# A change to a kernel

A Trainium2 kernel in raw Bass. Each change is traced through the code before it is run; then its result is given, and at the end why.

## The inputs

From the reference program:

~~~python
D_MODEL = 1024
BATCH = 1
SEQ = 256
DEPTH = 2
N_MOD = 6
EPS = 1e-6
SSM_EXPAND = 2
SSM_D_INNER = SSM_EXPAND * D_MODEL
SSM_HEAD_DIM = 64
SSM_HEADS = SSM_D_INNER // SSM_HEAD_DIM
SSM_GROUPS = 4
SSM_STATE = 128
SSM_CONV = 4
SSM_CHUNK = 128
SSM_CONV_DIM = SSM_D_INNER + 2 * SSM_GROUPS * SSM_STATE
ATT_HEAD_DIM = 64
ATT_KV_HEADS = D_MODEL // ATT_HEAD_DIM
ATT_PATTERNS = ((128, 1), (512, 4), (2048, 16))
ATT_GROUPS = len(ATT_PATTERNS)
ATT_Q_HEADS = ATT_GROUPS * ATT_KV_HEADS
ATT_WIDTH = ATT_KV_HEADS * ATT_HEAD_DIM
REL_BUCKETS = 32
REL_MAX_DIST = 2048
HY_SIZES = (SSM_D_INNER, SSM_CONV_DIM, SSM_HEADS, ATT_Q_HEADS * ATT_HEAD_DIM, ATT_WIDTH, ATT_WIDTH)
HY_SPLITS = tuple(int(v) for v in np.cumsum(HY_SIZES)[:-1])
HY_IN_DIM = sum(HY_SIZES)
HY_OUT_DIM = SSM_D_INNER + ATT_WIDTH
CONV_WIDTH = 31
FFN_HIDDEN = -(-8 * D_MODEL // (3 * 256)) * 256
N_EVEN = (DEPTH + 1) // 2
N_ODD = DEPTH // 2
GRID_W = 64
CTX_LEN = 256
N_MIXERS = 2
NORM_EPS = 1e-6
def setup_inputs(seed=0):
    out = dict(first_inputs(seed))
    for name, value in second_inputs(seed + 1).items():
        if name != "x":
            out[name + "_2"] = value
    return out
def setup_inputs(seed=0):
    import zlib
    import numpy as np
    out = dict(_drawn_inputs(seed))
    spreads = {}
    factors = {'hy_conv_b': 8.0,
     'hy_d_skip': 3.451,
     'hy_ssm_norm_g': 4.3,
     'rel_table': 8.0,
     'cv_b_pw1': 8.0,
     'cv_b_dw': 7.63,
     'cv_ln_g': 4.998,
     'cv_ln_b': 8.0,
     'cv_b_pw2': 8.0,
     'norm_g_2': 3.548,
     'rwkv_w1_2': 8.0,
     'rwkv_w2_2': 8.0,
     'rwkv_a0_2': 8.0,
     'rwkv_k_k_2': 3.28,
     'rwkv_k_a_2': 3.434,
     'rwkv_lnx_g_2': 7.622,
     'rwkv_lnx_b_2': 8.0,
     'mla_q_norm_g_2': 8.0,
     'mla_w_qb_2': 3.243,
     'mla_kv_norm_g_2': 8.0}
    for name, (base, spread) in spreads.items():
        noise = np.random.default_rng([zlib.crc32(name.encode()), seed]).standard_normal(out[name].shape)
        drawn = base * np.exp(spread * noise) if base else spread * noise
        out[name] = __import__('jax').numpy.asarray(drawn.astype(out[name].dtype))
    for name, factor in factors.items():
        out[name] = (out[name] * factor).astype(out[name].dtype)
    return out
~~~

## The kernel

This version passes the check below. Parts that the changes do not touch are left out, as marked.

~~~python
import math
from contextlib import ExitStack
import numpy as np
import concourse.bass as bass
from concourse import mybir
F32 = mybir.dt.float32
U8 = mybir.dt.uint8
I32 = mybir.dt.int32
ACT = mybir.ActivationFunctionType
ALU = mybir.AluOpType
AX = mybir.AxisListType.X
P = 128
D = 1024
T = 256
KT = D // P
RING = 4
# ... lines 17 to 22 left out
ST_Z, ST_XS, ST_B, ST_C, ST_Q, ST_K, ST_V = 0, 16, 32, 36, 40, 64, 72
# ... lines 24 to 37 left out
_SLOTS = [("mod0", 4), ("hyin", 20), ("hyout", 6), ("up0", 11), ("down0", 6), ("pw1", 4), ("pw2", 2),
          ("up1", 11), ("down1", 6), ("mlain", 4), ("mlab", 3),
          ("mlaout", 2)]
FIRST = {}
NSLOTS = 0
for _name, _n in _SLOTS:
    FIRST[_name] = NSLOTS
# ... lines 45 to 52 left out
    def __init__(self, eng, sem, done=0):
        self.eng, self.sem, self.done, self.n = eng, sem, done, 0
# ... lines 55 to 62 left out
def wait_slot(k, eng, n, turn=0):
    eng.wait_ge(k.slot_landed[n % RING], turn * 16 + 16 * (n // RING + 1))
def load_ahead(k, sp, first, count):
    def one(n, turn):
        sp.wait_ge(k.slot_used, turn * RING + (n + 1))
        sp.dma_start(k.ring[:, n % RING, :], k.stream[turn * RING + (n + RING)]).then_inc(
            k.slot_landed[n % RING], 16)
    count = min(count, NSLOTS - RING - first)
    turns = count // RING
    if turns > 1:
        with sp.Fori(0, turns) as t:
            for j in range(RING):
                one(first + j, t)
        for j in range(turns * RING, count):
            one(first + j, 0)
    else:
        for j in range(count):
            one(first + j, 0)
def ring_tile(k, n, kt, col, width=P):
    return k.ring[:, n % RING, kt * 512 + col:kt * 512 + col + width]
def row(k, name, i=0, n=1):
# ... lines 84 to 87 left out
def stage_setup(nc, k, a, cvec):
    with ExitStack() as ctx:
# ... lines 90 to 93 left out
        def _(sp):
            sp.dma_start(cvec, a["cvec"][:, 0:D].to_broadcast([P, D])).then_inc(landed, 16)
# ... lines 96 to 107 left out
def stage_mod(nc, k, first, vec, out, bias):
    with ExitStack() as ctx:
        block = ctx.enter_context(nc.Block())
        @block.sync
        def _(sp):
            load_ahead(k, sp, first, RING)
            sp.wait_ge(k.x_landed, 16)
        @block.vector
        def _(dve):
            for j in range(RING):
                wait_slot(k, dve, first + j)
                w = k.ring[:, (first + j) % RING, :]
                for q in range(4):
                    c = 4 * j + q
                    wt = w[:, q * D:(q + 1) * D]
                    ins = mod_tile(nc, wt, wt, vec, out[:, c:c + 1], bias[:, c:c + 1])
                ins.then_inc(k.slot_used, 1)
# ... lines 125 to 192 left out
def slot_products(k, pe, n, turn, rhs, outs, kts=range(KT), start=True, stop=True, width=P):
    wait_slot(k, pe, n, turn)
    for i, out in enumerate(outs):
        for kt in kts:
            mm = pe.matmul(out, ring_tile(k, n, kt, i * P), rhs[kt], start=start and kt == kts[0],
# ... lines 198 to 201 left out
def stage_hyin(nc, k, h, y, a, dtok, vec, table):
    first = FIRST["hyin"]
    mod_w = k.ctx[:].rearrange("p i t -> p (i t)")
    HALVES = [(n, n + 1) if n < NPIECE else (0, 0) for n in range(NFIRST)]
    with ExitStack() as ctx:
# ... lines 207 to 212 left out
        def sem(name):
            return ctx.enter_context(nc.semaphore(name))
# ... lines 215 to 221 left out
        def place(n):
            return ST_XS + 4 * n if n < 6 else ST_Z + 4 * (n - 6)
# ... lines 224 to 226 left out
        def _(sp):
# ... lines 228 to 231 left out
            load_ahead(k, sp, first, NFIRST)
            sp.wait_ge(bias_masked, 1)
            sp.dma_start(table.ap(), flat[:]).then_inc(bias_kept, 16)
# ... lines 235 to 242 left out
        def _(pe):
# ... lines 244 to 252 left out
            for n in range(NFIRST):
# ... lines 254 to 258 left out
                slot_products(k, pe, first + n, 0, rhs, outs).then_inc(k.slot_used, 1)
        @block.vector
        def _(dve):
# ... lines 262 to 266 left out
            def half_slot(n):
                dve.wait_ge(mod_landed, 16 * (n + 1))
                for q in range(2):
                    c = 16 + 2 * n + q
                    wt = mod_w[:, q * D:(q + 1) * D]
                    ins = mod_tile(nc, wt, wt, vec, k.mod[:, c:c + 1], row(k, "adab0", c))
                ins.then_inc(mod_half, 1)
            def convolve(p):
                dve.wait_ge(stored_act, p // 2 + 1)
                dve.wait_ge(stored_dve, p // 2 + 1)
                for tap in range(4):
                    for e in range(2):
                        i = 2 * p + e
                        src = y[:, i + ST_XS, :]
# ... lines 281 to 293 left out
            for n in range(NFIRST):
# ... lines 295 to 298 left out
                dve.wait_ge(k.slot_used, first + n + 1)
# ... lines 300 to 302 left out
        def _(act):
            for n in range(NFIRST):
                for p in turns(n):
                    for e in range(2):
                        act.wait_ge(conv_summed, 2 * p + e + 1)
                        nc.scalar.activation(y[:, 2 * p + e + ST_XS, :], acc[:, e, :], ACT.Silu).then_inc(conv_stored, 1)
                act.wait_ge(k.slot_used, first + n + 1)
# ... lines 310 to 312 left out
def stage_ssm(nc, k, a, h, y, dtok, vec, table, bias_landed):
    first = FIRST["hyin"] + NFIRST
    NT = 40
    with ExitStack() as ctx:
        def sb(name, shape):
            return ctx.enter_context(nc.sbuf_tensor("ssd_" + name, shape, F32))
        def sem(name):
            return ctx.enter_context(nc.semaphore("ssd_" + name))
# ... lines 321 to 323 left out
        cvec = sb("cvec", [P, D])
# ... lines 325 to 351 left out
        def group(g):
            hv = hd[:].rearrange("p r (c h) -> p r c h", c=2)[:, :, :, 8 * g:8 * g + 8]
            return y[:, g + ST_B, :], y[:, g + ST_C, :], y[:, 4 * g + ST_XS:4 * g + ST_XS + 4, :], hv
        @block.sync
        def _(sp):
            sp.dma_start(hrow[:], a["headrow"].rearrange("p (r h) -> p r h", r=2)).then_inc(landed, 16)
            load_ahead(k, sp, first, NT // 4)
            sp.wait_ge(gated, 4)
            for i in range(3):
                load_bias(sp, y, table, bias_landed, i)
# ... lines 362 to 368 left out
        def _(pe):
            def project(t):
# ... lines 371 to 375 left out
                for kt in range(KT):
                    mm = pe.matmul(k.psum[6 + pair % 2][:, (t % 2) * T:(t % 2 + 1) * T],
                                   ring_tile(k, n, kt, (t % 4) * P), h[:, kt, :], start=(kt == 0), stop=(kt == KT - 1))
                if t % 4 == 1:
                    mm.then_inc(half_up, 1)
                if t % 4 == 3:
                    mm.then_inc(k.slot_used, 1)
# ... lines 383 to 458 left out
        def _(dve):
# ... lines 460 to 462 left out
            def mod_piece(n):
                dve.wait_ge(mod_landed, 16 * (n - NPIECE + 1))
                dve.wait_ge(cvec_kept, 1)
                for q in range(2):
                    c = 16 + 2 * n + q
                    wt = mod_w[:, q * D:(q + 1) * D]
                    ins = mod_tile(nc, wt, wt, cvec[:], k.mod[:, c:c + 1], row(k, "adab0", c))
# ... lines 470 to 494 left out
            for g in range(4):
# ... lines 496 to 525 left out
                for c in range(2):
                    dve.wait_ge(y_up, g * 2 + (c + 1))
                    for i in range(4):
                        ins = nc.vector.scalar_tensor_tensor(
                            y[:, g * 4 + ST_XS + i, c * P:(c + 1) * P], xs[:, i, c * P:(c + 1) * P],
# ... lines 531 to 536 left out
                own = y[:, ST_XS + 4 * g:ST_XS + 4 * g + 4, :]
# ... lines 538 to 543 left out
            for i in range(16):
                nc.vector.scalar_tensor_tensor(y[:, ST_XS + i, :], y[:, ST_XS + i, :], row(k, "ssmg", i), rstd, ALU.mult,
                                               ALU.mult)
            for n in range(NPIECE + 4, 16):
                mod_piece(n)
        @block.scalar
        def _(act):
            def store(t):
                if t % 2 == 0:
                    return
                pair = t // 2
                if pair % 2 == 0:
                    act.wait_ge(half_up, pair // 2 + 1)
                else:
                    act.wait_ge(k.slot_used, first + pair // 2 + 1)
                at = ST_Q + 2 * pair
                if at == ST_V:
                    act.wait_ge(cvec_kept, 1)
                dst = y[:, at:at + 2, :] if at < ST_K else y[:, at:at + 2, ::-1]
                nc.scalar.copy(dst, k.psum[6 + pair % 2].rearrange("p (i t) -> p i t", i=2)).then_inc(stored, 1)
            act.wait_ge(landed, 16)
            nc.scalar.activation(w[:, AROW, 0:HEADS], hrow[:, 1, :], ACT.Exp).then_inc(done, 1)
            act.wait_ge(dt_step, 2)
            nc.scalar.activation(w[:, EXPD, :], w[:, ABS, :], ACT.Exp, scale=-1.0).then_inc(done, 1)
            act.wait_ge(dt_step, 3)
            nc.scalar.activation(w[:, LOG1, :], w[:, ONEP, :], ACT.Ln).then_inc(done, 1)
            for q in range(4):
                ins = nc.scalar.activation(y[:, 4 * q:4 * q + 4, :], y[:, 4 * q:4 * q + 4, :], ACT.Silu)
            ins.then_inc(z_ready, 1)
            store(1)
            store(3)
            act.wait_ge(dt_step, 13)
            nc.scalar.activation(w[:, EXPD, :], w[:, BACK, :], ACT.Exp).then_inc(done, 1)
            def decay(g, b):
                act.wait_ge(masked, g * 4 + (b + 1))
                nc.scalar.activation(seg[:, b, :, :], seg[:, b, :, :], ACT.Exp).then_inc(decayed, 1)
                if b >= 2:
                    if g:
                        act.wait_ge(y_up, 2 * g)
                    nc.scalar.activation(cdec[:, b - 2, :, :].rearrange("p h l -> p (h l)"),
                                         k.psum[4 + b % 2][:], ACT.Exp).then_inc(rowed, 1)
            for g in range(4):
                t = 4 + 5 * g
                decay(g, 0)
                decay(g, 1)
                store(t)
                decay(g, 2)
                decay(g, 3)
                store(t + 1)
                act.wait_ge(states_up, g + 1)
                if g:
                    act.wait_ge(y_up, 2 * g)
                nc.scalar.copy(state[:], k.psum[3][:]).then_inc(state_down, 1)
                for i in range(2, 5):
                    store(t + i)
            for g in range(4):
                store(24 + g)
                act.wait_ge(gated, g + 1)
                if g == 0:
                    act.wait_ge(y_up, 8)
                if g >= 2:
                    act.wait_ge(sq_summed, g - 1)
                nc.scalar.activation(squares[:, g % 2, :], y[:, ST_XS + 4 * g:ST_XS + 4 * g + 4, :].rearrange(
                    "p i t -> p (i t)"), ACT.Square).then_inc(squared, 1)
            act.wait_ge(normed, 1)
            nc.scalar.activation(rstd, rstd, ACT.Sqrt).then_inc(rooted, 1)
            for t in range(28, NT):
                store(t)
def bias_tiles(y):
    return [y[:, lo:lo + 6, :].rearrange("p (e g) v -> p e g v", e=2) for lo in (0, 6, ST_B)]
def load_bias(sp, y, table, landed, i):
    for e in range(2):
# ... lines 616 to 623 stand in the diff
        def sem(name):
            return ctx.enter_context(nc.semaphore("att_" + name))
        bias = bias_tiles(y)
        prob = sb("prob", [P, 2, 2, 3, NQ])
        diag = sb("diag", [P, 2, 2, 2, P])
        ptok = sb("ptok", [P, 2, 2, NQ])
        vtok = y[:, ST_V:ST_V + NPAIR, :].rearrange("p i (c v) -> p i c v", c=2)
        stat = sb("stat", [P, NPAIR, 2, 6])
        late_scored, early_scored, late_biased, early_biased = (sem(n) for n in (
            "late_scored", "early_scored", "late_biased", "early_biased"))
# ... lines 634 to 649 stand in the diff
                for g in range(3):
                    for e in range(2):
                        mm = pe.matmul(k.psum[2 * e + g // 2][:, (g % 2) * T:(g % 2 + 1) * T],
                                       y[rows(e), ST_Q + 8 * g + i, P:T], y[rows(e), ST_K + i, :], start=True,
                                       stop=True)
                mm.then_inc(late_scored, 1)
            def early_scores(i):
                if not i:
                    pe.wait_ge(v_down, 2)
                for g in range(3):
                    for e in range(2):
                        mm = pe.matmul(k.psum[4 + e][:, g * P:(g + 1) * P], y[rows(e), ST_Q + 8 * g + i, 0:P],
                                       y[rows(e), ST_K + i, P:T], start=True, stop=True)
                mm.then_inc(early_scored, 1)
            def turn_v(bank):
                for c in range(4):
                    mm = pe.transpose(k.psum[bank][:, c * P:(c + 1) * P],
                                      y[:, ST_V + 2 * (bank - 4) + c // 2, (c % 2) * P:(c % 2 + 1) * P], ident)
                mm.then_inc(v_up, 1)
            def turn(i):
                for e in range(2):
                    pe.wait_ge(normed, 2 * i + e + 1)
                    if not i:
                        pe.wait_ge(v_down, 3 + e)
                    if i:
                        pe.wait_ge(p_down, 2 * i + e - 1)
                    for c in range(3):
                        for g in range(3):
                            mm = pe.matmul(k.psum[6 + e][:, c * P:(c + 1) * P],
                                           prob[:, i % 2, e, g, c * P:(c + 1) * P], diag[:, i % 2, e, c // 2, :],
                                           start=(g == 0), stop=(g == 2))
                    mm.then_inc(turned, 1)
            def values(i):
                pe.wait_ge(p_down, 2 * i + 2)
                for bank, at, kb, first, last in ((4, 2, 1, True, True), (5, 0, 0, True, False),
                                                  (5, 1, 1, False, True)):
                    for e in range(2):
                        mm = pe.matmul(k.psum[bank][rows(e), NQ:512], vtok[:, i, kb, 64 * e:64 * e + 64],
                                       ptok[:, i % 2, e, at * P:(at + 1) * P], start=first, stop=last,
                                       skip_group_check=True)
                mm.then_inc(o_up, 1)
            for i in range(NPAIR + 2):
                if i < NPAIR:
                    late_scores(i)
# ... lines 694 to 699 stand in the diff
                    pe.wait_ge(o_down, i - 2)
                if i >= 2:
# ... lines 702 to 707 stand in the diff
        def _(dve):
            s = Steps(dve, step)
            def biased(i, e, late):
                if late:
                    dve.wait_ge(late_scored, i + 1)
                    src = k.banks[:, 1024 * e:1024 * e + 3 * T].rearrange("p (g v) -> p g v", g=3)
                    dst, lo, n = prob[:, i % 2, e, :, 0:T], 0, T
                else:
                    dve.wait_ge(early_scored, i + 1)
                    src = k.psum[4 + e][:, 0:NQ].rearrange("p (g v) -> p g v", g=3)
                    dst, lo, n = prob[:, i % 2, e, :, T:NQ], 1, P
                nc.vector.tensor_tensor_reduce(dst, src, bias[i % 3][:, e, :, 0:n], -0.125, 3e38, ALU.add, ALU.min,
                                               stat[:, i, e, lo:lo + 1]).then_inc(
                                                   late_biased if late else early_biased, 1)
            def norm(i):
                for e in range(2):
                    dve.wait_ge(exped, 4 * i + 2 * e + 2)
                    s(nc.vector.reciprocal(stat[:, i, e, 4:6], stat[:, i, e, 2:4]))
                    if i >= 2:
                        dve.wait_ge(turned, 2 * (i - 2) + e + 1)
                    nc.vector.tensor_scalar(diag[:, i % 2, e, 0, :], ident, stat[:, i, e, 4:5], None, ALU.mult)
                    nc.vector.tensor_scalar(diag[:, i % 2, e, 1, :], ident, stat[:, i, e, 5:6], None,
                                            ALU.mult).then_inc(normed, 1)
            def output(i):
                dve.wait_ge(o_up, i + 1)
                nc.vector.tensor_copy(y[:, ST_Q + i, 0:P], k.psum[4][:, NQ:512])
                nc.vector.tensor_copy(y[:, ST_Q + i, P:T], k.psum[5][:, NQ:512]).then_inc(o_down, 1)
            for i in range(NPAIR + 2):
                if i < NPAIR:
                    dve.wait_ge(bias_landed[i % 3], 96 * (i // 3 + 1))
                    if i >= 2:
                        dve.wait_ge(turned, 2 * (i - 1))
                    for late in (True, False):
                        for e in range(2):
                            biased(i, e, late)
                if 2 <= i < NPAIR:
# ... lines 744 to 749 stand in the diff
        def _(act):
            def exps(i):
                for e in range(2):
                    for late in (True, False):
                        lo, n0, n1 = (0, 0, T) if late else (1, T, NQ)
                        act.wait_ge(late_biased if late else early_biased, 2 * i + e + 1)
                        p = prob[:, i % 2, e, :, n0:n1]
                        nc.scalar.activation(p, p, ACT.Exp, bias=stat[:, i, e, lo:lo + 1], scale=-1.0,
                                             accum_out=stat[:, i, e, 2 + lo:3 + lo]).then_inc(exped, 1)
            def probs(i):
                for e in range(2):
                    act.wait_ge(turned, 2 * i + e + 1)
                    if i >= 2:
                        act.wait_ge(o_up, i - 1)
                    nc.scalar.copy(ptok[:, i % 2, e, :], k.psum[6 + e][:, 0:NQ]).then_inc(p_down, 1)
            for bank in range(4, 8):
                act.wait_ge(v_up, bank - 3)
                nc.scalar.copy(vtok[:, 2 * (bank - 4):2 * (bank - 3), :, :].rearrange("p i c v -> p (i c v)"),
                               k.psum[bank]).then_inc(v_down, 1)
            for i in range(NPAIR + 1):
                if i < NPAIR:
                    exps(i)
                if i >= 1:
                    probs(i - 1)
def stage_out(nc, k, first, rhs, gain, ahead=RING):
    groups = 2
    per = -(-len(rhs) // KT)
    with ExitStack() as ctx:
        done = ctx.enter_context(nc.semaphore("out_done"))
        block = ctx.enter_context(nc.Block())
        @block.sync
        def _(sp):
            load_ahead(k, sp, first, groups * per - RING + ahead)
        @block.tensor
        def _(pe):
            n = first
            for grp in range(groups):
                for part in range(per):
                    kts = range(min(KT, len(rhs) - part * KT))
                    wait_slot(k, pe, n)
                    for i in range(4):
                        for kt in kts:
                            mm = pe.matmul(k.psum[grp * 4 + i][:, 0:T], ring_tile(k, n, kt, i * P),
                                           rhs[part * KT + kt], start=(part == 0 and kt == 0),
                                           stop=(part == per - 1 and kt == kts[-1]))
                    mm.then_inc(k.slot_used, 1)
                    n += 1
        @block.vector
        def _(dve):
            for grp in range(groups):
                dve.wait_ge(k.slot_used, first + (grp + 1) * per)
                for i in range(4):
                    m = grp * 4 + i
                    nc.vector.scalar_tensor_tensor(k.x[:, m, :], k.psum[m][:, 0:T], gain[:, m:m + 1], k.x[:, m, :],
                                                   ALU.mult, ALU.add)
def stage_ffn(nc, k, h, up, down, gain, which, mods, cvec, vectors, bias, ahead=RING):
    count = FT // 2
    turns = count // RING
    NM, nv = 12, len(vectors)
    with ExitStack() as lay:
        hid = lay.enter_context(nc.sbuf_tensor(f"ffn_hidden{which}", [P, FT, T], F32))
        with ExitStack() as ctx:
            gate = ctx.enter_context(nc.sbuf_tensor(f"ffn_gate{which}", [P, 2, 512], F32))
            gated = ctx.enter_context(nc.semaphore("ffn_gated"))
            stored = ctx.enter_context(nc.semaphore("ffn_stored"))
            mod_w = ctx.enter_context(nc.sbuf_tensor(f"next_w{which}", [P, 2, SLOT], F32))
            mod_landed = [k.by_pool[f"ffn{which}_{i}_landed"] for i in ("even", "odd")]
            mod_summed = ctx.enter_context(nc.semaphore("mod_summed"))
            vec = ctx.enter_context(nc.sbuf_tensor(f"next_vec{which}", [P, nv, D], F32))
# ... lines 819 to 830 left out
            def _(sp):
                sp.dma_start(vec[:].rearrange("p v n -> p (v n)"), cvec.to_broadcast([P, nv * D])).then_inc(
                    vec_landed, 16)
                load_ahead(k, sp, up, count)
# ... lines 835 to 847 left out
            def _(pe):
                rhs = [h[:, kt, :] for kt in range(KT)]
                def one(j, t):
# ... lines 851 to 853 left out
                    slot_products(k, pe, up + j, t, rhs, outs).then_inc(k.slot_used, 1)
                over_slots(pe, one)
            @block.scalar
            def _(act):
                act.wait_ge(vec_landed, 16)
                nc.scalar.activation(vec[:], vec[:], ACT.Silu).then_inc(vec_ready, 1)
                def one(j, t):
                    act.wait_ge(k.slot_used, t * RING + (up + j + 1))
# ... lines 862 to 865 left out
            def _(dve):
                dve.sem_inc(stored, 2)
                dve.wait_ge(vec_ready, 1)
                def mod(j, t):
# ... lines 870 to 873 left out
                    for q in range(4):
                        c = 4 * n + q
                        wt = mod_w[:, j % 2, q * D:(q + 1) * D]
                        for v, dst in enumerate(vectors):
                            ins = mod_tile(nc, wt if v == nv - 1 else junk[:, q * D:(q + 1) * D], wt, vec[:, v, :],
                                           dst[:, c:c + 1], bias[:, c:c + 1])
                    ins.then_inc(mod_summed, 1)
                def one(j, t):
                    if j <= turns * RING:
                        mod(j, t)
                    if j >= turns * RING:
                        mod(j + 1, 0)
# ... lines 886 to 890 left out
        stage_out(nc, k, down, [hid[:, i, :] for i in range(FT)], gain, ahead)
def stage_conformer(nc, k, a, h):
# ... lines 893 to 895 left out
    with ExitStack() as lay:
# ... lines 897 to 899 left out
        first = FIRST["pw1"]
        with ExitStack() as ctx:
# ... lines 902 to 912 left out
            def _(sp):
                load_ahead(k, sp, first, NS)
# ... lines 915 to 925 left out
            def _(pe):
                rhs = [h[:, kt, :] for kt in range(KT)]
                for j in range(NS):
                    outs = [k.psum[2 * j + i // 2][:, (i % 2) * T:(i % 2 + 1) * T] for i in range(4)]
                    slot_products(k, pe, first + j, 0, rhs, outs).then_inc(k.slot_used, 1)
# ... lines 931 to 940 left out
            def _(act):
                for j in range(NS):
                    act.wait_ge(k.slot_used, first + j + 1)
# ... lines 944 to 987 left out
        with ExitStack() as ctx:
# ... lines 989 to 1009 left out
            def _(dve):
                s = Steps(dve, step)
                dve.wait_ge(meant, 1)
                s(nc.vector.tensor_scalar(mean[:, 0, :], k.psum[0][:, 0:T], 1.0 / D, None, ALU.mult))
# ... lines 1014 to 1016 left out
                s(nc.vector.tensor_scalar(mean[:, 1, :], k.psum[1][:, 0:T], 1.0 / D, EPS, ALU.mult, ALU.add))
# ... lines 1018 to 1031 left out
        first = FIRST["pw2"]
        with ExitStack() as ctx:
# ... lines 1034 to 1036 left out
            def _(sp):
                load_ahead(k, sp, first, 2)
            @block.tensor
            def _(pe):
                rhs = [u[:, kt, PAD:] for kt in range(KT)]
                for j in range(2):
                    outs = [k.psum[4 * j + i][:, 0:T] for i in range(4)]
                    slot_products(k, pe, first + j, 0, rhs, outs).then_inc(k.slot_used, 1)
            @block.scalar
            def _(act):
                for m in range(KT):
                    act.wait_ge(k.slot_used, first + m // 4 + 1)
# ... lines 1049 to 1051 left out
            def _(dve):
                for m in range(KT):
                    dve.wait_ge(biased, m + 1)
                    nc.vector.scalar_tensor_tensor(k.x[:, m, :], v[:, m, :], k.mod[:, 64 + m:65 + m], k.x[:, m, :],
# ... lines 1056 to 1061 left out
def mod2(k, layer, part, ctx=False):
    c = 24 * layer + part
    return k.next_mod[:, int(ctx), c:c + 8]
def stage_rwkv_in(nc, k, a, h, lora, rkv, mixes):
    R, K, V, G, W, A = range(6)
    HALF = KT // 2
    with ExitStack() as ctx:
        def sb(name, *shape):
            return ctx.enter_context(nc.sbuf_tensor(name, [P, *shape], F32))
        def sem(name):
            return ctx.enter_context(nc.semaphore(name))
        xx, w1 = sb("shifted", KT, 512), sb("lora_in_sb", KT, 256)
        bufs = [sb(f"mixed{i}", KT, 512) for i in range(4)]
        w0 = k.ring[:].rearrange("p r s -> p (r s)")[:, 0:3 * D].rearrange("p (j c m) -> p j c m", j=3, c=KT)
# ... lines 1076 to 1209 left out
def stage_rwkv_scan(nc, k, a, lora, rkv, mixes, xa, o):
# ... lines 1211 to 1226 left out
    first = FIRST["mlain"]
# ... lines 1228 to 1241 left out
        def sem(name):
            return ctx.enter_context(nc.semaphore("rw_" + name))
# ... lines 1244 to 1927 left out
def second_block(nc, k, a):
    stage_scales(nc, k, [(k.gain[:, 8 * i:8 * i + 8], mod2(k, i // 2, SC, i % 2 == 1),
                          row(k, f"norm2_{i // 2}", 0, 8)) for i in range(4)])
    mixes = nc.dram_tensor("rwkv_mixes", (4, P, KT, 512), F32).ap()
    with ExitStack() as lay:
        lora = lay.enter_context(nc.sbuf_tensor("lora", [P, 2, 512], F32))
        rkv = lay.enter_context(nc.sbuf_tensor("rkv", [P, 2, 3, 512], F32))
        with nc.sbuf_tensor("h_both", [P, KT, 512], F32) as h:
            stage_norms(nc, k, [(k.ctx[:], k.gain[:, 8:16], mod2(k, 0, SH, True), h[:, :, 0:T]),
                                (k.x[:], k.gain[:, 0:8], mod2(k, 0, SH), h[:, :, T:2 * T])], KT, T, "rwkv")
# ... lines 1938 to 1943 left out
def stage_mla_in(nc, k, a, h, rope, qc, kvc, kpe, gate):
    first = FIRST["mlain"]
    X = slice(T, 2 * T)
    with ExitStack() as ctx:
# ... lines 1948 to 1953 left out
        def _(sp):
            load_ahead(k, sp, first, 4)
        @block.tensor
        def _(pe):
            both, x_only = [h[:, kt, :] for kt in range(KT)], [h[:, kt, X] for kt in range(KT)]
            def tile(n, i, out, rhs):
                for kt in range(KT):
                    mm = pe.matmul(out, ring_tile(k, n, kt, i * P), rhs[kt], start=(kt == 0), stop=(kt == KT - 1))
# ... lines 1962 to 1965 left out
            tile(first, 3, b[2][:], both).then_inc(k.slot_used, 1)
# ... lines 1967 to 1969 left out
            mm.then_inc(k.slot_used, 1)
            for j in range(2):
# ... lines 1972 to 1976 left out
                mm.then_inc(k.slot_used, 1)
        @block.scalar
        def _(act):
            act.wait_ge(k.slot_used, first + 1)
            nc.scalar.copy(qc[:, 0:2, :].rearrange("p i t -> p (i t)"), b[0][:]).then_inc(act_evac, 1)
            nc.scalar.copy(qc[:, 2, :], b[1][:, 0:T]).then_inc(act_evac, 1)
            act.wait_ge(k.slot_used, first + 2)
            for i in range(2):
                nc.scalar.copy(kvc[:, i, :], b[3 + i][:])
            for j in range(2):
                act.wait_ge(k.slot_used, first + 3 + j)
# ... lines 1988 to 1991 left out
        def _(dve):
            s = Steps(dve, step)
            dve.wait_ge(k.slot_used, first + 2)
# ... lines 1995 to 1998 left out
def stage_mla_up(nc, k, rope, qc, kvc, kn, v, qn, qp):
    first = FIRST["mlab"]
    with ExitStack() as ctx:
# ... lines 2002 to 2008 left out
        def _(sp):
            load_ahead(k, sp, first, 3)
        @block.tensor
        def _(pe):
            w = k.ring[:, first % RING, :]
            wait_slot(k, pe, first)
            for m in range(8):
                for kt in range(2):
                    mm = pe.matmul(b[m][:], w[:, kt * D + m * P:kt * D + (m + 1) * P], kvc[:, kt, :],
                                   start=(kt == 0), stop=(kt == 1))
                mm.then_inc(done, 1)
            for c in range(4):
                for n in range(2):
                    pe.wait_ge(act_evac, 2 * c + n + 1)
                    for kt in range(2):
                        mm = pe.matmul(b[2 * c + n][:], kvc[:, kt, c * P:(c + 1) * P],
                                       w[:, 2 * D + kt * D + n * 512:2 * D + kt * D + (n + 1) * 512],
                                       start=(kt == 0), stop=(kt == 1))
                    mm.then_inc(done, 1)
            for sl, (lo, tiles, banks) in enumerate((((0, D), 8, range(0, 4)), ((0, 512), 8, range(4, 8)))):
                wait_slot(k, pe, first + 1 + sl)
                w = k.ring[:, (first + 1 + sl) % RING, :]
                for m in range(tiles):
# ... lines 2032 to 2034 left out
                    for kt in range(3):
                        if sl == 0:
                            at = kt * D + m * P
# ... lines 2038 to 2041 left out
                if sl == 0:
                    mm.then_inc(k.slot_used, 2)
                else:
                    mm.then_inc(k.slot_used, 1)
        @block.scalar
        def _(act):
# ... lines 2048 to 2050 left out
            act.wait_ge(k.slot_used, first + 2)
# ... lines 2052 to 2055 left out
        def _(dve):
# ... lines 2057 to 2060 left out
            dve.wait_ge(k.slot_used, first + 3)
# ... lines 2062 to 2076 left out
        def sem(name):
            return ctx.enter_context(nc.semaphore("mla_" + name))
# ... lines 2079 to 2177 left out
def stage_mla(nc, k, a):
    with ExitStack() as lay:
# ... lines 2180 to 2183 left out
        with nc.semaphore("mla_consts") as landed, nc.Block() as block:
# ... lines 2185 to 2188 left out
        with ExitStack() as inner:
            h = inner.enter_context(nc.sbuf_tensor("mla_h", [P, KT, 512], F32))
            stage_norms(nc, k, [(k.ctx[:], k.gain[:, 24:32], mod2(k, 1, SH, True), h[:, :, 0:T]),
                                (k.x[:], k.gain[:, 16:24], mod2(k, 1, SH), h[:, :, T:2 * T])], KT, T, "mla")
            stage_mla_in(nc, k, a, h, rope, qc, kvc, kpe, gate)
        stage_norm(nc, k, qc[:], 3, T, row(k, "qg", 0, 3), None, qc, "mlaq")
        stage_norm(nc, k, kvc[:], 2, 512, row(k, "kvg", 0, 2), None, kvc, "mlakv")
        kn, v, qn, qp = sb("kn", [P, KT, 512]), sb("vt", [P, 4, D]), sb("qn", [P, KT, T]), sb("qp", [P, 4, T])
        stage_mla_up(nc, k, rope, qc, kvc, kn, v, qn, qp)
        stage_mla_attention(nc, k, kn, v, qn, qp, kpe, gate)
        stage_out(nc, k, FIRST["mlaout"], [gate[:, i, :] for i in range(KT)], mod2(k, 1, GT))
def build(nc, a, out):
    with ExitStack() as top:
        k = Core()
        k.stream = a["stream"]
        k.ring = top.enter_context(nc.sbuf_tensor("ring", [P, RING, SLOT], F32))
        k.par = top.enter_context(nc.sbuf_tensor("par", [P, NPAR], F32))
        k.con = top.enter_context(nc.sbuf_tensor("con", [P, NCON], F32))
        k.x = top.enter_context(nc.sbuf_tensor("x", [P, KT, T], F32))
        k.ctx = top.enter_context(nc.sbuf_tensor("ctx", [P, KT, T], F32))
        k.mod = top.enter_context(nc.sbuf_tensor("mod", [P, 96], F32))
        k.next_mod = top.enter_context(nc.sbuf_tensor("next_mod", [P, 2, 48], F32))
        k.gain = top.enter_context(nc.sbuf_tensor("gain", [P, 32], F32))
        k.banks = top.enter_context(nc.psum_tensor("bank", [P, 8 * 512], F32))
        k.psum = [k.banks[:, b * 512:(b + 1) * 512] for b in range(8)]
        k.slot_landed = [top.enter_context(nc.semaphore(f"slot_landed{s}")) for s in range(RING)]
        k.slot_used = top.enter_context(nc.semaphore("slot_used"))
        k.x_landed = top.enter_context(nc.semaphore("x_landed"))
        k.w1_landed = top.enter_context(nc.semaphore("lora_in_landed"))
        k.by_pool = {n: top.enter_context(nc.semaphore(n)) for n in (
            "hyin_mod_landed", "ssm_mod_landed", "ffn0_even_landed", "ffn0_odd_landed", "ffn1_even_landed", "ffn1_odd_landed",
            "fed0", "fed1", "fed2", "fed3", "fed4", "fed5", "wout_landed")}
        k.first_stage_sem = max(m.num for m in k.by_pool.values()) + 1
        first_block(nc, k, a)
        stage_clear(nc, k)
        second_block(nc, k, a)
        stage_store(nc, k, out)
def stage_clear(nc, k):
    with nc.Block() as block:
        @block.sync
        def _(sp):
            sp.sem_clear(range(k.first_stage_sem, 256))
def stage_store(nc, k, out):
    with nc.semaphore("out_stored") as stored, nc.Block() as block:
        @block.sync
        def _(sp):
            sp.dma_start(out, k.x[:]).then_inc(stored, 16)
            sp.wait_ge(stored, 16)
def first_block(nc, k, a):
    with ExitStack() as lay:
        h = lay.enter_context(nc.sbuf_tensor("h", [P, KT, T], F32))
        with nc.sbuf_tensor("y", [P, NY, T], F32) as y:
            vec = y[:, ST_V:ST_V + 4, :].rearrange("p i t -> p (i t)")
            stage_setup(nc, k, a, vec)
            stage_mod(nc, k, FIRST["mod0"], vec, k.mod[:, 0:16], row(k, "adab0", 0, 16))
            stage_scales(nc, k, [(k.gain[:, 0:8], k.mod[:, 8:16], row(k, "nmix0", 0, 8))])
            stage_norm(nc, k, k.x[:], KT, T, k.gain[:, 0:8], k.mod[:, 0:8], h, "mix0")
            stage_hybrid(nc, k, a, h, y, vec)
        stage_scales(nc, k, [(k.gain[:, 8:16], k.mod[:, 32:40], row(k, "nffn0", 0, 8))])
        stage_norm(nc, k, k.x[:], KT, T, k.gain[:, 8:16], k.mod[:, 24:32], h, "ffn0")
        stage_ffn(nc, k, h, FIRST["up0"], FIRST["down0"], k.mod[:, 40:48], 0, a["mod_stream"][0], a["cvec"][:, 0:D], [k.mod[:, 48:96]],
                  row(k, "adab1", 0, 48))
        stage_scales(nc, k, [(k.gain[:, 0:8], k.mod[:, 56:64], row(k, "nmix1", 0, 8)),
                             (k.gain[:, 8:16], k.mod[:, 80:88], row(k, "nffn1", 0, 8))])
        stage_norm(nc, k, k.x[:], KT, T, k.gain[:, 0:8], k.mod[:, 48:56], h, "mix1")
        stage_conformer(nc, k, a, h)
        stage_norm(nc, k, k.x[:], KT, T, k.gain[:, 8:16], k.mod[:, 72:80], h, "ffn1")
        stage_ffn(nc, k, h, FIRST["up1"], FIRST["down1"], k.mod[:, 88:96], 1, a["mod_stream"][1],
                  a["cvec"][:, D:3 * D], [k.next_mod[:, 0, :], k.next_mod[:, 1, :]], row(k, "modb0", 0, 48), ahead=0)
        stage_norm(nc, k, k.x[:], KT, T, row(k, "final1", 0, 8), None, k.x, "final1")
def stage_hybrid(nc, k, a, h, y, vec):
    with ExitStack() as lay:
        dtok = lay.enter_context(nc.sbuf_tensor("dtok", [P, 2 * HEADS], F32))
        table = nc.dram_tensor("bias_table", (48, 384), F32)
# ... lines 2263 to 2271 stand in the diff
    kk, n = w.shape
    kslots, nslots = -(-kk // D), -(-n // 512)
    full = np.zeros((kslots * D, nslots * 512), w.dtype)
    full[:kk, :n] = w
    return full.reshape(kslots, KT, P, nslots, 512).transpose(3, 0, 2, 1, 4).reshape(-1, P, SLOT)
def _pairs(a, b, width=256):
    n = a.shape[1] // width
    both = np.stack([a.reshape(D, n, width), b.reshape(D, n, width)], 2)
    return both.reshape(D, 2 * a.shape[1])
def _one_slot(parts):
    flat = np.concatenate([p.reshape(P, -1) for p in parts], 1)
    out = np.zeros((1, P, SLOT), flat.dtype)
    out[0, :, :flat.shape[1]] = flat
    return out
def _turned(w):
# ... lines 2287 to 2293 stand in the diff
    w = i["hy_w_in"][0]
    s[1] = _slots(np.concatenate([w[:, DI:DI + CONV_DIM], w[:, :DI], w[:, DI + CONV_DIM + HEADS:]], 1))
    w = i["mla_w_in_2"][0]
    qc, kvc, kpe, gate = w[:, :384], w[:, 384:640], w[:, 640:672], w[:, 672:]
    swapped = np.concatenate([kpe[:, 16:], kpe[:, :16]], 1)
    s += [_slots(np.concatenate([qc] + [kpe] * 4, 1)), _slots(np.concatenate([kvc] + [swapped] * 4, 1)),
          _slots(gate)]
    kvb = i["mla_w_kvb_2"][0].reshape(256, 16, 2, 64)
    qb = i["mla_w_qb_2"][0].reshape(384, 16, 96)
    rope_order = [4 * t + j for t in range(4) for j in (0, 2, 1, 3)]
    qr = qb[:, rope_order, 64:]
    s += [_one_slot([_cols(kvb[:, :, 0].reshape(256, 1024)), _cols(kvb[:, :, 1].reshape(256, 1024))]),
          _one_slot([_cols(qb[:, :, :64].reshape(384, 1024))]),
          _one_slot([_cols(qr.reshape(384, 512)),
                     _cols(np.concatenate([qr[:, :, 16:], qr[:, :, :16]], 2).reshape(384, 512))]),
          _slots(i["mla_w_out_2"][0])]
    stream = np.concatenate(s, 0)
    assert stream.shape == (NSLOTS, P, SLOT), (stream.shape, NSLOTS)
    return stream
def _rows(*vectors):
    return np.concatenate([v.reshape(-1, P).T for v in vectors], 1)
def lay_par(i):
    conv = np.stack([*i["hy_conv_w"][0], i["hy_conv_b"][0]], 0)
    dw = np.stack([*i["cv_w_dw"][0], i["cv_b_dw"][0]], 0)
    rw = np.stack([i["rwkv_w0_2"][0, 0], i["rwkv_w0_2"][0, 1], i["rwkv_a0_2"][0, 0], i["rwkv_a0_2"][0, 1],
                   i["rwkv_k_k_2"][0], i["rwkv_k_a_2"][0], i["rwkv_r_k_2"][0].reshape(-1),
                   i["rwkv_lnx_g_2"][0], i["rwkv_lnx_b_2"][0]], 0)
    def tilewise(m):
        return m.reshape(m.shape[0], -1, P).transpose(1, 0, 2)
    par = _rows(i["ada_b"][0], i["ada_b"][1], i["mod_b_2"][0], i["mod_b_2"][1],
                i["norm_mix_g"][0], i["norm_mix_g"][1], i["norm_ffn_g"][0], i["norm_ffn_g"][1],
                i["final_norm_g"], tilewise(conv), np.repeat(i["hy_d_skip"][0], 64), i["hy_ssm_norm_g"][0],
                i["cv_b_pw1"][0], tilewise(dw), i["cv_ln_g"][0], i["cv_ln_b"][0], i["cv_b_pw2"][0],
                i["norm_g_2"][0], i["norm_g_2"][1], i["rwkv_mu_2"][0], i["final_g_2"], i["mla_q_norm_g_2"][0],
                i["mla_kv_norm_g_2"][0], tilewise(rw), np.zeros((9 * P,), rw.dtype))
    assert par.shape == (P, NPAR), (par.shape, NPAR)
    return par
def t5_bucket(dist):
    n = np.maximum(dist, 1).astype(np.float32)
    large = np.float32(16) + np.log(n / np.float32(16)) / np.float32(math.log(2048 / 16)) * np.float32(16)
    return np.where(dist < 16, dist, np.minimum(large.astype(np.int32), 31))
def constants():
    p, f = np.arange(P)[:, None], np.arange(P)[None, :]
    f32 = np.float32
    out = {}
    out["con"] = np.concatenate([(p == f), np.ones((P, P)), (p // 64 == f // 64), (p <= f),
                                 np.where(f >= p, 0.0, NEG), (p + f == P - 1)], 1).astype(f32)
    dist = np.arange(384) - (P - 1)
    bucket = t5_bucket(np.maximum(dist, 0))
    onehot = ((np.arange(32)[:, None] == bucket[None]) & (dist >= 0)[None]).astype(f32)
    allowed = [(dist >= 0) & (dist <= 128), (dist >= 0) & (dist % 4 == 0), (dist >= 0) & (dist % 16 == 0)]
    negs = np.concatenate([np.where(np.tile(a, (16, 1)), 0.0, NEG) for a in allowed], 0).astype(f32)
    out["bias_onehot"], out["bias_neg"] = onehot, negs
    s32, col = p % 32, np.arange(64)[None, :]
    out["gram_mask"] = np.where(col < 32, s32 <= col, s32 < col - 32).astype(f32)
    hd, g = np.arange(8)[:, None], np.arange(512)[None, :]
    out["head_sel"] = ((hd // 2 == g // P) & (hd % 2 == g % P // 64)).astype(f32)
    out["chunk_starts"] = np.broadcast_to((np.arange(512) % 32 != 0), (P, 512)).astype(f32).copy()
    out["half_masks"] = np.concatenate([p < 64, p >= 64] + [p // 32 == q for q in range(4)], 1).astype(f32)
    tok = np.arange(T)
    inv = (1.0 / (f32(10000.0) ** (np.arange(0, 16, 2, dtype=f32) / f32(16)))).astype(f32)
    ang = np.concatenate([(tok // 64).astype(f32)[:, None] * inv, (tok % 64).astype(f32)[:, None] * inv], 1)
    cos, sin = np.cos(ang).T.astype(f32), np.sin(ang).T.astype(f32)
    out["rope"] = np.tile(np.concatenate([np.concatenate([cos, cos]), np.concatenate([-sin, sin])], 1), (4, 1))
    return out
def lay_inputs(i):
    def tokens(x):
        return _cols(np.ascontiguousarray(x.reshape(T, D).T))
    w = i["hy_w_in"][0]
    out = constants()
    out["stream"] = lay_stream(i)
    rest = _turned(i["ada_w"][0][:, 2 * D:])
    out["mod_rest"] = rest.reshape(-1, P, 2, SLOT // 2).transpose(0, 2, 1, 3).reshape(-1, P, SLOT // 2)
    out["mod_stream"] = np.stack([_turned(i["ada_w"][1]), np.concatenate([_turned(m) for m in i["mod_w_2"]], 0)], 0)
    out["cvec"] = np.concatenate([i["c"].reshape(1, D), i["c_2"].reshape(1, D), i["c_ctx_2"].reshape(1, D)], 1)
# ... lines 2369 to 2374 left out
    out["rwout"] = i["rwkv_w_out_2"][0].reshape(KT, P, D)
# ... lines 2376 to 2378 left out
    out["lora_out"] = np.stack([i["rwkv_w2_2"][0].reshape(P, D), i["rwkv_a2_2"][0].reshape(P, D)], 1)
    return {n: np.ascontiguousarray(v) for n, v in out.items()}
def kernel(**inputs):
# ... lines 2382 to 2391 left out
    return got.transpose(2, 1, 0).reshape(1, T, D)
~~~

## The check

Each version is built for the chip and then run in the instruction-level simulator with its race detector on. The run must end, and the outputs must be finite and agree with the reference within bounds. A version can fail by a data race, a semaphore race, a deadlock, NaN or inf, wrong values, a read of memory that it has not written, or a refusal by the build. The simulator fills memory that was never written with NaN and refuses most reads of bytes that still belong to an earlier tile.

## Change 1, to the kernel above

~~~diff
--- before.py
+++ after.py
@@ -616,8 +616,9 @@
         for g in range(3):
             src = bass.AP(table, (g * 16 + 2 * i + e) * 384, [[1, P], [1, T]])
             sp.dma_start(bias_tiles(y)[i % 3][:, e, g, :], src).then_inc(landed[i % 3], 16)
-def stage_attention(nc, k, a, y, table, bias_landed):
+def stage_attention(nc, k, a, y, table, bias_landed, gain):
     NQ, NPAIR = 3 * P, 8
+    first = FIRST["hyout"]
     with ExitStack() as ctx:
         def sb(name, shape):
             return ctx.enter_context(nc.sbuf_tensor("att_" + name, shape, F32))
@@ -634,16 +635,32 @@
         exped, normed, turned, p_down = (sem(n) for n in ("exped", "normed", "turned", "p_down"))
         v_up, v_down, o_up, o_down, step = (sem(n) for n in ("v_up", "v_down", "o_up", "o_down", "step"))
         ident = const(k, "ident")
+        part_up, part_down = sem("part_up"), sem("part_down")
         block = ctx.enter_context(nc.Block())
         def rows(e):
             return slice(64 * e, 64 * e + 64)
+        def part_bank(m):
+            return k.psum[1 + 2 * (m % 2)][:, T:2 * T]
         @block.sync
         def _(sp):
             for i in range(3, NPAIR):
                 sp.wait_ge(early_biased, 2 * (i - 2))
                 load_bias(sp, y, table, bias_landed, i)
+            load_ahead(k, sp, first, 4)
         @block.tensor
         def _(pe):
+            def ssm_out(m, part):
+                n = first + 2 * (m // 4) + part
+                wait_slot(k, pe, n)
+                if part == 0 and m >= 2:
+                    pe.wait_ge(part_down, m - 1)
+                for kt in range(KT):
+                    mm = pe.matmul(part_bank(m), ring_tile(k, n, kt, (m % 4) * P), y[:, ST_XS + KT * part + kt, :],
+                                   start=(part + kt == 0), stop=(part == 1 and kt == KT - 1))
+                    if part and m % 4 == 3 and kt == KT - 2:
+                        mm.then_inc(k.slot_used, 1)
+                if part:
+                    mm.then_inc(part_up, 1)
             def late_scores(i):
                 if i:
                     pe.wait_ge(late_biased, 2 * i)
@@ -694,6 +711,8 @@
                 if not i:
                     for bank in range(4, 8):
                         turn_v(bank)
+                if i < NPAIR:
+                    ssm_out(i, 0)
                 if i:
                     pe.wait_ge(early_biased, 2 * min(i, NPAIR))
                 if i >= 3:
@@ -702,6 +721,7 @@
                     values(i - 2)
                 if i < NPAIR:
                     early_scores(i)
+                    ssm_out(i, 1)
                 if 1 <= i <= NPAIR:
                     turn(i - 1)
         @block.vector
@@ -744,6 +764,9 @@
                     output(i - 2)
                 if 1 <= i <= NPAIR:
                     norm(i - 1)
+                    dve.wait_ge(part_up, i)
+                    nc.vector.scalar_tensor_tensor(k.x[:, i - 1, :], part_bank(i - 1), gain[:, i - 1:i], k.x[:, i - 1, :],
+                                                   ALU.mult, ALU.add).then_inc(part_down, 1)
                 if i >= NPAIR:
                     output(i - 2)
         @block.scalar
@@ -2263,9 +2286,8 @@
         stage_hyin(nc, k, h, y, a, dtok, vec, table)
         bias_landed = [lay.enter_context(nc.semaphore(f"att_bias_landed{n}")) for n in range(3)]
         stage_ssm(nc, k, a, h, y, dtok, vec, table, bias_landed)
-        stage_attention(nc, k, a, y, table, bias_landed)
-        rhs = [y[:, ST_XS + i, :] for i in range(16)] + [y[:, ST_Q + i, :] for i in range(8)]
-        stage_out(nc, k, FIRST["hyout"], rhs, k.mod[:, 16:24])
+        stage_attention(nc, k, a, y, table, bias_landed, k.mod[:, 16:24])
+        stage_out(nc, k, FIRST["hyout"] + 4, [y[:, ST_Q + i, :] for i in range(8)], k.mod[:, 16:24])
 def _cols(w):
     return w.reshape(w.shape[0] // P, P, w.shape[1]).transpose(1, 0, 2)
 def _slots(w, groups=None):
@@ -2287,7 +2309,7 @@
     n = w.shape[1] // P
     return w.T.reshape(n // 4, 4, P, D).transpose(0, 2, 1, 3).reshape(n // 4, P, SLOT)
 def lay_stream(i):
-    s = [_turned(i["ada_w"][0][:, :2 * D]), None, _slots(i["hy_w_out"][0]),
+    s = [_turned(i["ada_w"][0][:, :2 * D]), None, _slots(i["hy_w_out"][0])[[0, 1, 3, 4, 2, 5]],
          _slots(_pairs(i["ffn_w_gate"][0], i["ffn_w_up"][0])), _slots(i["ffn_w_down"][0]),
          _slots(_pairs(*np.split(i["cv_w_pw1"][0], 2, 1))), _slots(i["cv_w_pw2"][0]),
          _slots(_pairs(i["ffn_w_gate"][1], i["ffn_w_up"][1])), _slots(i["ffn_w_down"][1])]
~~~

### Trace

1. Hunks in order.
   - `load_bias` / signature: `stage_attention` gains `gain` and `first = FIRST["hyout"]`.
   - Semaphores `part_up` and `part_down`; `part_bank(m)` names columns 256:512 of PSUM bank 1 (m even) or 3 (m odd).
   - SP: `load_ahead(k, sp, first, 4)` after the bias loads.
   - PE: `ssm_out(m, part)` reads ring slots and `y[:, ST_XS + ...]`, writes `part_bank(m)`, and increments `k.slot_used` and `part_up`.
   - PE loop: `ssm_out(i, 0)` after `late_scores(i)`, `ssm_out(i, 1)` after `early_scores(i)`.
   - DVE: waits on `part_up`, adds the part into `k.x[:, i - 1, :]`, increments `part_down`.
   - `stage_hybrid`: `stage_out` now starts at `FIRST["hyout"] + 4` with 8 right-hand tiles.
   - `lay_stream`: the six hyout slots are reordered `[0, 1, 3, 4, 2, 5]`.

2. Weight order. `hy_w_out` has HY_OUT_DIM = 3072 rows and 1024 columns, so `_slots` gives 3 row slots for each of 2 column slots: (n0: k0, k1, k2), (n1: k0, k1, k2). After reordering: n0k0, n0k1, n1k0, n1k1, n0k2, n1k2. `n = first + 2 * (m // 4) + part` takes slots 0, 1 for m 0..3 and 2, 3 for m 4..7. Column `(m % 4) * P` picks the output tile. `stage_out` with 8 tiles has `per = 1` and takes slots 4 and 5. The values line up.

3. Sources in `y`. Are tiles 16..31 intact during attention? `bias_tiles` uses tiles 0..5, 6..11 and 32..37; Q is 40..63, K 64..71, V 72 upward. `output(i)` writes tiles 40..47. The SSM stage's last DVE instructions scale tiles 16..31 before its block ends. These reads are written data and nothing overwrites them.

4. Ring position on entry. `_SLOTS` gives FIRST["hyout"] = 4 + 20 = 24. The mod stage makes 4 increments. `stage_hyin` makes NFIRST and `stage_ssm` has NT = 40 with one increment at each `t % 4 == 3`, hence 10. `first = FIRST["hyin"] + NFIRST`, and hyout must follow at 24, so NFIRST = 10 and `slot_used` is 24. The SSM stage's `load_ahead(..., NT // 4)` issues entries through 14 + 9 + 4 = 27. Slots 24..27 therefore arrive without help from the new SP line. For n = 24, `wait_slot` asks `slot_landed[0]` for 16 * 7 = 112; for 27, `slot_landed[3]` for 112. PE can get through all 8 parts.

5. Releases of the ring. `ssm_out` holds the only new release:
   `if part and m % 4 == 3 and kt == KT - 2: mm.then_inc(k.slot_used, 1)`.
   - m = 0, 1, 2: none.
   - m = 3, part 0: none, since `part` is 0. Part 1, kt = 6: one increment, 24 to 25.
   - m = 4, 5, 6: none.
   - m = 7, part 1, kt = 6: one increment, 25 to 26.
   The last matmul carries `part_up`, a different semaphore. The increments total two, while four slots (24..27) are consumed.

6. Who waits for the other two? `load_ahead(k, sp, first, 4)`: `min(4, NSLOTS - RING - 24)` is 4, since NSLOTS is 86. `turns` = 1, so the plain loop runs:
   - j = 0: wait `slot_used >= 25`, load entry 28 into ring slot 0. Met after m = 3.
   - j = 1: wait >= 26, load entry 29 into slot 1. Met after m = 7.
   - j = 2: wait >= 27. Value is 26.
   - j = 3: wait >= 28.
   Can another engine raise it? The attention DVE raises `part_down`, `normed`, `step`, biased and output counts; ACT raises `exped`, `p_down`, `v_down`; PE's other increments are `late_scored`, `early_scored`, `v_up`, `turned`, `o_up`. None touches `slot_used`. `stage_out` on PE would raise it, but only after this block; even if PE ran on, its slots 28 and 29 would bring the count to 28 while its DVE waits `slot_used >= 28 + 1` and then 30. For group 1 that is 30 against 28. So the count falls short whether or not the block end joins the engines. The wait on 27 inside the attention block is never met with a join. This is a certain hang.

7. Is the early release at kt = 6 a hazard as well? The first release (25) lets SP refill slot 0, which belongs to entry 24. Its last read is m = 3 part 0; the Trainium skill's TensorE page says matmuls complete in program order, so that read is over. The second release (26) permits a refill of slot 1, entry 25, last read at m = 3, kt = 7, part 1, long before m = 7. With the short count no live slot is overwritten.

8. `part_bank` data lifetime. Part m reuses the bank of m - 2. `pe.wait_ge(part_down, m - 1)` at m = 2 needs 1, the read of part 0; at m = 7 it needs 6, the read of part 5. DVE at loop i waits `part_up >= i`; at i = 8 that is 8, given by m = 7. Does this cycle? PE m = 2 needs the DVE's loop 1 accumulation, which needs `norm(0)`, which needs ACT's exps of pair 0 and `part_up` 1. DVE loop 1 also needs `early_scored` 2, given by PE iteration 1. All precede PE's m = 2 point, so no cycle arises here. `turn(1)` and later parts follow the same pattern.

9. Accumulation bits. `late_scores` uses columns 0:256 of banks 1 and 3 with `start=True`, which clears the bits of the whole bank. Part 0 to part 1 of one m has only `values` and `early_scores` in between, both in banks 4 and 5. The next `late_scores` comes after the group's stop, so no partial sum loses its bits.

10. Bank sharing across engines. After `late_scores(0)` gives `late_scored` 1, DVE's `biased(0, 0, True)` reads `k.banks[:, 0:768]`, columns 0:256 of bank 1 included. PE goes through `turn_v` and then `ssm_out(0, 0)`, writing columns 256:512 of bank 1 with no wait on `late_biased`. Are they ordered? `early_biased` is waited on only after that part. The bytes are disjoint, but the PSUM page warns that a TensorE write and a VectorE read on one bank and quadrant collide whatever the columns. The collision depends on timing; for m = 0, `turn_v` separates the two somewhat. For i = 1, `ssm_out(1, 0)` writes bank 3 directly after `late_scores(1)` while DVE can be reading bank 3 for e = 1. This is a real second fault, possible by overlap, and whether the race detector reports disjoint columns of a bank is not shown by the code.

11. Second overlap of the same kind: DVE's read of `part_bank(i - 1)` follows `norm(i - 1)`, while PE's `late_scores(i + 1)` needs only `late_biased` and the end of `turn(i - 1)`. Same banks, disjoint columns, no wait on `part_down`.

12. Operands. The new DVE instruction has one PSUM tensor, one SBUF tensor and a `[P, 1]` scalar `gain[:, i - 1:i]`, which is within the PSUM page's limit of one PSUM tensor input. Each matmul writes 256 fp32 columns within one bank. No space is added in SBUF.

13. Weighing. The layout, operands and accumulation close. Two faults remain: unordered bank sharing between PE and DVE, dependent on overlap and on bank-level tracking, and the release count, short by two on every schedule. SP is expected to stand at `slot_used >= 27` with the value at 26, so the forecast is a hang, with the bank conflict as the competing outcome.

Verdict before the run: it deadlocks (chance of passing: 2 in 100).

### Result

The version failed with a data race.

~~~text
PsumBankConflict: PSUM bank conflict (core 0): DVE READ(bank) and the earlier PE WRITE(bank) both use PSUM bank 1, partitions 0-31, and nothing orders them: the earlier instruction is PE instruction #923 and engine DVE is only synchronized with PE instructions through #906.
Prior Instruction I-2202 :  PE Matmult wait:S[slot_landed0]>=112 out=[dt.float32@bank_set+768:[[4096, 128], [1, 256]]] in=[dt.float32@y_set+4096:[[20480, 128], [1, 256]], dt.float32@ring_set:[[16384, 128], [1, 128]]] start_tensor_calc=True stop_tensor_calc=False tile_size=(128, 128) tile_position=(0, 0) 
Current Instruction I-2701 : DVE TENSOR_TENSOR_REDUCE_ADD_MIN wait:S[att_late_scored]>=1 out=[dt.float32@att_prob_set:[[4608, 128], [384, 3], [1, 256]], dt.float32@att_stat_set:[[96, 128], [1, 1]]] in=[dt.float32@bank_set:[[4096, 128], [1, 768]], dt.float32@y_set:[[20480, 128], [1, 768]], 300000000000000000000000000000000000000, -0.125] isa_opcode=174 verify=True op_name=TENSOR_TENSOR_REDUCE_ADD_MIN rd1_en=True subdim=0 shape=CustomDveShape.TTSS imm2=0.0 row=2 perf_max=0 stateful=False 
~~~

## Trying a fix

Step 10 found this: PE #923, `ssm_out(0, 0)`, writes bank 1 while DVE knows PE only through #906 by `att_late_scored`. PE must wait for both late reads. Step 11's missing `part_down` wait and step 6's two missing `slot_used` releases need mending too.

~~~diff
--- before.py
+++ after.py
@@ -653,6 +653,6 @@
                 n = first + 2 * (m // 4) + part
                 wait_slot(k, pe, n)
-                if part == 0 and m >= 2:
-                    pe.wait_ge(part_down, m - 1)
+                if part == 0:
+                    pe.wait_ge(late_biased, 2 * m + 2)
                 for kt in range(KT):
                     mm = pe.matmul(part_bank(m), ring_tile(k, n, kt, (m % 4) * P), y[:, ST_XS + KT * part + kt, :],
@@ -665,4 +665,6 @@
                 if i:
                     pe.wait_ge(late_biased, 2 * i)
+                if i >= 2:
+                    pe.wait_ge(part_down, i - 1)
                 for g in range(3):
                     for e in range(2):
@@ -696,4 +698,6 @@
                                            prob[:, i % 2, e, g, c * P:(c + 1) * P], diag[:, i % 2, e, c // 2, :],
                                            start=(g == 0), stop=(g == 2))
+                            if i % 4 == 2 and e + c + g == 0:
+                                mm.then_inc(k.slot_used, 1)
                     mm.then_inc(turned, 1)
             def values(i):
~~~

Each part now follows both late reads of its pair, and `late_scores(i)` follows the read of part `i - 2`. The DVE work behind both waits needs only earlier PE work, so no cycle appears. The first matmuls of `turn(2)` and `turn(6)` follow the last reads of entries 25 and 27, so `slot_used` goes 25, 26, 27, 28. The remaining risk is a conflict or value error that left-out lines or the first message hide. Chance of passing: 86 in 100.

The patched version passed the check.

The check passes with three hunks together; none was tested alone, and the patched version was not run on a chip. The patch cures the conflict by order and keeps the interleaving. It gives up overlap: for even m the DVE read at e = 0, count `2 * m + 1`, would suffice, and the `part_down` wait also holds back scores for banks that it does not concern. `pe.wait_ge(late_biased, 2 * i)` is now redundant.

## Why change 1 failed

The PSUM page of the Trainium skill says to guard PSUM by bank × quadrant, not by address, so disjoint columns give no protection. Before the change, banks 0 to 3 held only scores in this loop, guarded by `late_scored` and `late_biased`, and the output product ran in a later block. On a chip the results could be wrong: the page measures `PSUM_COLLISION` and wrong read data on overlap. This kernel on a chip: not run.

The trace in hindsight. Step 13 went wrong by ranking the hang first. Step 10 had the exact pair but called it "possible by overlap" and credited `turn_v` with separating the two "somewhat"; delay is not an order. The only wait in `ssm_out(0, 0)` was on `slot_landed`, so the conflict stood at pair 0, long before SP could stand at 27.

The hang of steps 5 and 6 follows from the printed counts, two releases for four slots, but no run reached it alone. The patched version adds a release at the first matmul of `turn(2)` and of `turn(6)`, so the count reaches 28. Step 11's reverse access follows from the printed waits; it too was not run alone, and the `part_down` wait in `late_scores` orders it.

Step 6 gives NSLOTS as 86; `_SLOTS` sums to 79. The `min` is still 4, so nothing changes. Step 3 calls the scaling of tiles 16..31 the SSM stage's last DVE instructions; a loop of `mod_piece(n)` calls is printed after it. The scaling is still inside that block, so the conclusion stands.

To carry over. When a new matmul uses spare columns of a PSUM bank that VectorE or ScalarE reads or writes, demand a semaphore path in both directions per bank and quadrant. Rank such a missing order by where it is first met, ahead of a hang that needs later trips.
